# A change to a kernel

A Trainium2 kernel in Tile. Each change is traced through the code before it is run; then its result is given, and at the end why.

## The inputs

From the reference program:

~~~python
D_MODEL = 1024
BATCH = 1
SEQ = 256
DEPTH = 2
FOX_HEADS = 4
FOX_HEAD_DIM = 64
MOBA_HEADS = 4
MOBA_HEAD_DIM = 64
MOBA_BLOCK = 256
MOBA_TOPK = 3
MOBA_Q_CHUNK = 32
MLA_HEADS = 8
MLA_NOPE_DIM = 64
MLA_ROPE_DIM = 32
MLA_V_DIM = 64
MLA_Q_RANK = 256
MLA_KV_RANK = 128
ROPE_THETA = 10000.0
T5_BUCKETS = 32
T5_MAX_DISTANCE = 128
Q_BLOCK = 128
D_FF = -(-8 * D_MODEL // (3 * 256)) * 256
RMS_EPS = 1e-6
FOX_W = FOX_HEADS * FOX_HEAD_DIM
MOBA_W = MOBA_HEADS * MOBA_HEAD_DIM
MLA_W = MLA_HEADS * MLA_V_DIM
MIX_WIDTH = FOX_W + MOBA_W + MLA_W
IN_SIZES = (FOX_W, FOX_W, FOX_W, FOX_HEADS, MOBA_W, MOBA_W, MOBA_W, MLA_Q_RANK, MLA_KV_RANK, MLA_ROPE_DIM)
IN_WIDTH = 3 * FOX_W + FOX_HEADS + 3 * MOBA_W + MLA_Q_RANK + MLA_KV_RANK + MLA_ROPE_DIM
kernel_name = 'hybrid_fox_moba_mla_block'
_drawn_inputs = setup_inputs
def setup_inputs(seed: int = 0) -> dict:
    key = jax.random.key(seed)
    ks = jax.random.split(key, 20)
    f32 = jnp.float32
    def nrm(k, shape, scale):
        return jax.random.normal(k, shape, f32) * scale
    def gain(k, shape):
        return 1.0 + 0.1 * jax.random.normal(k, shape, f32)
    L = DEPTH
    return {
        'x': nrm(ks[0], (BATCH, SEQ, D_MODEL), 1.0),
        'c': nrm(ks[1], (BATCH, D_MODEL), 1.0),
        't5_table': nrm(ks[2], (T5_BUCKETS, MOBA_HEADS), 0.5),
        'w_ada': nrm(ks[3], (L, D_MODEL, 6 * D_MODEL), D_MODEL ** -0.5),
        'b_ada': nrm(ks[4], (L, 6 * D_MODEL), 0.02),
        'g_mix_pre': gain(ks[5], (L, D_MODEL)),
        'g_mix_post': gain(ks[6], (L, D_MODEL)),
        'w_in': nrm(ks[7], (L, D_MODEL, IN_WIDTH), D_MODEL ** -0.5),
        'b_forget': 2.0 + 0.5 * jax.random.normal(ks[8], (L, FOX_HEADS), f32),
        'g_q_lat': gain(ks[9], (L, MLA_Q_RANK)),
        'w_uq': nrm(ks[10], (L, MLA_Q_RANK, MLA_HEADS * (MLA_NOPE_DIM + MLA_ROPE_DIM)), MLA_Q_RANK ** -0.5),
        'g_kv_lat': gain(ks[11], (L, MLA_KV_RANK)),
        'w_ukv': nrm(ks[12], (L, MLA_KV_RANK, MLA_HEADS * (MLA_NOPE_DIM + MLA_V_DIM)), MLA_KV_RANK ** -0.5),
        'g_group': gain(ks[13], (L, MIX_WIDTH)),
        'w_out': nrm(ks[14], (L, MIX_WIDTH, D_MODEL), MIX_WIDTH ** -0.5),
        'g_ffn_pre': gain(ks[15], (L, D_MODEL)),
        'g_ffn_post': gain(ks[16], (L, D_MODEL)),
        'w_gate_up': nrm(ks[17], (L, D_MODEL, 2 * D_FF), D_MODEL ** -0.5),
        'w_down': nrm(ks[18], (L, D_FF, D_MODEL), D_FF ** -0.5),
    }
def setup_inputs(seed=0):
    import zlib
    import numpy as np
    out = dict(_drawn_inputs(seed))
    spreads = {}
    factors = {'g_q_lat': 3.483}
    for name, (base, spread) in spreads.items():
        noise = np.random.default_rng([zlib.crc32(name.encode()), seed]).standard_normal(out[name].shape)
        drawn = base * np.exp(spread * noise) if base else spread * noise
        out[name] = __import__('jax').numpy.asarray(drawn.astype(out[name].dtype))
    for name, factor in factors.items():
        out[name] = (out[name] * factor).astype(out[name].dtype)
    return out
~~~

## The kernel

This version passes the check below.

~~~python
import math
from contextlib import ExitStack
import concourse.bass as bass
import concourse.tile as tile
from concourse import mybir
from concourse._compat import with_exitstack
F32 = mybir.dt.float32
F32R = mybir.dt.float32r
AF = mybir.ActivationFunctionType
ALU = mybir.AluOpType
P = 128
L = 2
D = 1024
S = 256
KC = D // P
FF = 2816
NF = FF // P
EPS = 1e-6
NEG = -1.0e30
QSCALE = 96 ** -0.5
LOOKAHEAD = 3
LAG = 3
HEADF = 3
@with_exitstack
def block_kernel(ctx, tc, A, out):
    nc = tc.nc
    PE, DVE, ACT, POOL, SP = nc.tensor, nc.vector, nc.scalar, nc.gpsimd, nc.sync
    const = ctx.enter_context(tc.tile_pool(name="const", bufs=1))
    wpool = ctx.enter_context(tc.tile_pool(name="wpool", bufs=4))
    act = ctx.enter_context(tc.tile_pool(name="act", bufs=1))
    wk = ctx.enter_context(tc.tile_pool(name="wk", bufs=2))
    dram = ctx.enter_context(tc.tile_pool(name="dram", bufs=1, space=bass.MemoryType.DRAM))
    psum = ctx.enter_context(tc.tile_pool(name="psum", bufs=2, space=bass.MemoryType.PSUM))
    def pa(name, n=512):
        return psum.tile([P, n], F32, tag="pa", bufs=4, name=name)
    def pg(name, n=512):
        return psum.tile([P, n], F32, tag="pg", bufs=2, name=name)
    def pm(name, n=512):
        return psum.tile([P, n], F32, tag="pm", bufs=2, name=name)
    def mixer_order(l):
        va = [("a" if l == 0 else "b", l, j) for j in range(4)]
        vv = [("v1", l, 0), ("v1", l, 1), ("vm", l, 0)]
        o = va + vv if l == 0 else vv + va
        o += [("uq", l, 0), ("ukv", l, 0), ("qk", l, 0), ("qk", l, 1)]
        return o + [("out", l, j) for j in (2, 3, 0, 1)]
    def ffn_order(l):
        o = []
        for f in range(NF):
            o.append(("gu", l, f))
            if f % 2 == 1 and LAG <= f:
                o.append(("dn", l, (f - LAG) // 2))
        done = [j for k, _, j in o if k == "dn"]
        return o + [("dn", l, j) for j in range(len(done), NF // 2)]
    order = []
    for l in range(L):
        order += mixer_order(l) + ffn_order(l)
    where = {k: i for i, k in enumerate(order)}
    width = {"a": (896, 2), "v1": (876, 2), "ukv": (1024, 1)}
    ready = {}
    state = {"n": 0}
    def split(dst_h, dst_l, src):
        ACT.activation(dst_h, src, AF.Copy)
        DVE.tensor_tensor(dst_l, src, dst_h.bitcast(F32), op=ALU.subtract)
    def prep(key):
        kind, l, j = key
        step, nh = width.get(kind, (1024, 2))
        if kind == "v1" and j == 1:
            step, nh = 584, 1
        if kind == "b" and j == 1:
            nh = 1
        raw = wpool.tile([P, 2048], F32, tag="raw", bufs=3, name="raw_" + kind)
        src = A["w_" + kind]
        if kind == "v1":
            src = src[l, :, j * 1752:j * 1752 + step * nh]
        elif kind == "b":
            o = (0, 2048, 3072, 5120)[j]
            src = src[:, o:o + step * nh]
        else:
            src = src[j] if kind == "a" else src[l, j]
        SP.dma_start(raw[:, :step * nh], src)
        parts = []
        for u in range(nh):
            wh = wpool.tile([P, 1024], F32R, tag="wh", bufs=6, name="wh")
            wl = wpool.tile([P, 1024], F32R, tag="wl", bufs=6, name="wl")
            split(wh[:, :step], wl[:, :step], raw[:, u * step:(u + 1) * step])
            parts.append((wh[:, :step], wl[:, :step]))
        ready[key] = parts
    def weights(key):
        i = where[key]
        while state["n"] <= min(i + LOOKAHEAD, len(order) - 1):
            prep(order[state["n"]])
            state["n"] += 1
        return ready.pop(key)
    def mm3(ps, w, x, start, stop):
        PE.matmul(ps, w[0], x[1], start=start, stop=False)
        PE.matmul(ps, w[0], x[0], start=False, stop=False)
        PE.matmul(ps, w[1], x[0], start=False, stop=stop)
    def mm3t(ps, x, w, start, stop):
        PE.matmul(ps, x[1], w[0], start=start, stop=False)
        PE.matmul(ps, x[0], w[0], start=False, stop=False)
        PE.matmul(ps, x[0], w[1], start=False, stop=stop)
    first_set = ACT.preload_act_table_set("natural_log_exp_and_others")
    c_sb = const.tile([P, KC], F32, name="c_sb")
    SP.dma_start(c_sb, A["c"])
    x = const.tile([P, 2, D], F32, name="x")
    for t in range(2):
        ACT.dma_start(x[:, t, :], A["x"][:, t, :])
    consts = {}
    for n, w in (("ident", 128), ("tri", 128), ("mask", 256), ("qtab", 256), ("ktab", 128),
                 ("sel", 128), ("ones", 128)):
        consts[n] = const.tile([P, w], F32, name=n)
        ACT.dma_start(consts[n], A["k_" + n])
    ident, tri, mask, qtab, ktab, sel, ones = (consts[n] for n in (
        "ident", "tri", "mask", "qtab", "ktab", "sel", "ones"))
    cols = const.tile([P, L, 59], F32, name="cols")
    ACT.dma_start(cols, A["cols"])
    bfor = const.tile([P, L, 4], F32, name="bfor")
    ACT.dma_start(bfor, A["b_forget"][None, :, :].to_broadcast([P, L, 4]))
    mhalf = const.tile([P, 1], F32, name="mhalf")
    POOL.memset(mhalf, -0.5)
    zf = wk.tile([P, P], F32, tag="kt", bufs=2, name="zf")
    POOL.memset(zf, 0.0)
    zero = const.tile([P, P], F32R, name="zero")
    POOL.tensor_copy(zero, zf)
    epsc = const.tile([P, 1], F32, name="epsc")
    POOL.memset(epsc, EPS)
    ce = wk.tile([P, KC], F32, tag="ce", bufs=1, name="ce")
    ACT.activation(ce, c_sb, AF.Exp, scale=-1.0)
    DVE.tensor_scalar(ce, ce, 1.0, None, op0=ALU.add)
    cr = wk.tile([P, KC], F32, tag="cr", bufs=1, name="cr")
    DVE.reciprocal(cr, ce)
    DVE.tensor_tensor(cr, cr, c_sb, op=ALU.mult)
    crep = const.tile([P, KC, 32], F32, name="crep")
    DVE.tensor_copy(crep, cr[:, :, None].to_broadcast([P, KC, 32]))
    mobab = const.tile([P, 4, S], F32, name="mobab")
    def t5_bias():
        tab = wk.tile([32, 4], F32, tag="tab", bufs=1, name="tab")
        ACT.dma_start(tab, A["t5_table"])
        oneh = wk.tile([32, 512], F32, tag="xn", bufs=2, name="oneh")
        ACT.dma_start(oneh, A["k_onehot"])
        far = wk.tile([P, 512], F32, tag="xn", bufs=2, name="far")
        ACT.dma_start(far, A["k_far"][None, :].to_broadcast([P, 512]))
        scr = dram.tile([P, 4, 512], F32, name="scr")
        for h in range(4):
            tp = pg("tp")
            PE.matmul(tp, tab[:, h:h + 1].to_broadcast([32, P]), oneh, start=True, stop=True)
            band = wk.tile([P, 512], F32, tag="bg", bufs=2, name="band")
            DVE.tensor_tensor(band, tp, far, op=ALU.add)
            ACT.dma_start(scr[:, h, :], band)
        base = scr[:, :, :]
        toep = bass.AP(base.tensor, base.offset + 127, [[2047, P], [512, 4], [1, S]])
        ACT.dma_start(mobab, toep)
    def ada_chunk(l, j):
        raw = wpool.tile([P, KC, 256], F32, tag="ada", bufs=2, name="adaw")
        SP.dma_start(raw, A["w_ada"][l, j].rearrange("p (k c) -> p k c", k=KC))
        ps = pm("adap", 256)
        for kc in range(KC):
            g = kc % 4
            PE.matmul(ps[32 * g:32 * g + 32, :], crep[:, kc, :], raw[:, kc, :],
                      start=kc < 4, stop=kc >= 4, tile_position=(0, 32 * g))
        sb = wk.tile([P, 256], F32, tag="adasb", bufs=2, name="adasb")
        ACT.activation(sb, ps, AF.Copy)
        return sb
    def ada_scale(l, which, AB, kc):
        sb = ada_chunk(l, (0 if which == 0 else 12) + kc)
        ps = pm("adac", 256)
        for u in range(2):
            PE.transpose(ps[:, u * P:(u + 1) * P], sb[:, u * P:(u + 1) * P], ident)
        ab = AB[:, kc, :]
        DVE.tensor_reduce(ab, ps.rearrange("p (u g r) -> p u g r", u=2, g=4)[:, :, :, 0], op=ALU.add,
                          axis=mybir.AxisListType.X)
        o = which * 16 + 2 * kc
        DVE.tensor_tensor(ab, ab, cols[:, l, o:o + 2], op=ALU.add)
        gcol = 32 + which * 8 + kc
        DVE.scalar_tensor_tensor(ab[:, 1:2], ab[:, 1:2], 1.0, cols[:, l, gcol:gcol + 1],
                                 op0=ALU.add, op1=ALU.mult)
    def ada_gate(l, which, GP, j):
        sb = ada_chunk(l, (8 if which == 0 else 20) + j)
        ps = pm("adag", 256)
        PE.matmul(ps, sel, sb, start=True, stop=True)
        sl = slice(j * 256, (j + 1) * 256)
        bg = wk.tile([P, 2, 256], F32, tag="bg", bufs=2, name="bg")
        SP.dma_start(bg, A["bgate"][l, which, :, sl][None, :, :].to_broadcast([P, 2, 256]))
        DVE.tensor_tensor(GP[:, sl], ps, bg[:, 0, :], op=ALU.add)
        DVE.tensor_tensor(GP[:, sl], GP[:, sl], bg[:, 1, :], op=ALU.mult)
    ABs, GPs = {}, {}
    def gate_step(l, which, j):
        if j == 0:
            GPs[l, which] = act.tile([P, D], F32, tag="gp", bufs=1, name=f"gp{l}{which}")
        ada_gate(l, which, GPs[l, which], j)
    def scale_step(l, which, kc):
        if kc == 0:
            ABs[l, which] = act.tile([P, KC, 2], F32, tag="ab", bufs=3, name=f"ab{l}{which}")
        ada_scale(l, which, ABs[l, which], kc)
    def rstd_of(ms, extra=0.0):
        r = wk.tile([P, 1], F32, tag="rs1", bufs=4, name="rs1")
        DVE.tensor_scalar(r, ms, extra, EPS, op0=ALU.add, op1=ALU.add)
        POOL.tensor_tensor(r, r, mhalf, op=ALU.pow)
        return r
    def normed(t):
        ss = wk.tile([P, 1], F32, tag="ss", bufs=4, name="ss")
        xn = wk.tile([P, D], F32, tag="xn", bufs=2, name="xn")
        ACT.activation(xn, x[:, t, :], AF.Square, scale=1.0 / 32, accum_out=ss)
        r = rstd_of(ss)
        for n in range(2):
            sl = slice(n * 512, (n + 1) * 512)
            DVE.tensor_scalar(xn[:, sl], x[:, t, sl], r, None, op0=ALU.mult)
        return xn
    def modulate(dH, dL, src, ab):
        n = src.shape[-1]
        v = wk.tile([P, S], F32, tag="hv", bufs=2, name="hv")[:, :n]
        ACT.activation(v, src, AF.Identity, bias=ab[:, 0:1], scale=ab[:, 1:2])
        DVE.tensor_copy(dH, v)
        DVE.tensor_tensor(dL, v, dH.bitcast(F32), op=ALU.subtract)
    def pre_norm(AB, hH, hL, t):
        xn = normed(t)
        ts_ = slice(t * P, (t + 1) * P)
        for half in range(2):
            tp = pm("xT")
            for q in range(4):
                kc = half * 4 + q
                PE.transpose(tp[:, q * P:(q + 1) * P], xn[:, kc * P:(kc + 1) * P], ident)
            for q in range(4):
                kc = half * 4 + q
                modulate(hH[:, kc, ts_], hL[:, kc, ts_], tp[:, q * P:(q + 1) * P], AB[:, kc, :])
    def new_h(name):
        hH = act.tile([P, KC, S], F32R, tag="hH", bufs=1, name=name + "H")
        hL = act.tile([P, KC, S], F32R, tag="hL", bufs=1, name=name + "L")
        return hH, hL
    def post_norm(y, GP, t):
        s2 = wk.tile([P, 2], F32, tag="s2", bufs=4, name="s2")
        yg = wk.tile([P, D], F32, tag="xn", bufs=2, name="yg")
        junk = wk.tile([P, D], F32, tag="xn", bufs=2, name="junk2")
        for n in range(2):
            sl = slice(n * 512, (n + 1) * 512)
            ACT.activation(junk[:, sl], y[n], AF.Square, scale=1.0 / 32, accum_out=s2[:, n:n + 1])
            DVE.tensor_tensor(yg[:, sl], y[n], GP[:, sl], op=ALU.mult)
        r = rstd_of(s2[:, 0:1], s2[:, 1:2])
        for n in range(2):
            sl = slice(n * 512, (n + 1) * 512)
            DVE.scalar_tensor_tensor(x[:, t, sl], yg[:, sl], r, x[:, t, sl], op0=ALU.mult, op1=ALU.add)
    def rstd_bc(sq, n, name, after=None):
        ps = pm("st", S)
        PE.matmul(ps, ones, sq, start=True, stop=True)
        t = wk.tile([P, S], F32, tag="lnv", bufs=2, name=name)
        i = ACT.activation(t, ps, AF.Ln, bias=epsc, scale=1.0 / n)
        ACT.activation(t, t, AF.Exp, scale=-0.5)
        if after is not None:
            order_after(i, after)
        return t
    def order_after(inst, first):
        tc.add_manual_dep(inst.ins, first.ins.name,
                          mybir.DependencyInfo(mybir.DependencyClass.NoSync, mybir.DependencyReason.DATA),
                          reason="activation tables")
    def softmax(s, b0, b1):
        e = wk.tile([P, 384], F32, tag="e", bufs=3, name="e")
        mx = wk.tile([P, 2], F32, tag="mx", bufs=4, name="mx")
        DVE.tensor_tensor_reduce(out=e[:, 0:P], in0=s[:, 0:P], in1=b0, op0=ALU.add, op1=ALU.max,
                                 scale=1.0, scalar=-3.0e38, accum_out=mx[:, 0:1])
        DVE.tensor_tensor_reduce(out=e[:, P:3 * P], in0=s[:, P:3 * P], in1=b1, op0=ALU.add, op1=ALU.max,
                                 scale=1.0, scalar=-3.0e38, accum_out=mx[:, 1:2])
        nm = wk.tile([P, 2], F32, tag="nm", bufs=4, name="nm")
        DVE.tensor_scalar(nm, mx, -1.0, None, op0=ALU.mult)
        sm = wk.tile([P, 2], F32, tag="sm", bufs=4, name="sm")
        ACT.activation(e[:, 0:P], e[:, 0:P], AF.Exp, bias=nm[:, 0:1], accum_out=sm[:, 0:1])
        ACT.activation(e[:, P:3 * P], e[:, P:3 * P], AF.Exp, bias=nm[:, 1:2], accum_out=sm[:, 1:2])
        ri = wk.tile([P, 2], F32, tag="ri", bufs=4, name="ri")
        DVE.reciprocal(ri, sm)
        DVE.tensor_scalar(e[:, 0:P], e[:, 0:P], ri[:, 0:1], None, op0=ALU.mult)
        DVE.tensor_scalar(e[:, P:3 * P], e[:, P:3 * P], ri[:, 1:2], None, op0=ALU.mult)
        return e
    def pv(e, o, lo, v0, v1):
        pt = pg("pt")
        for i in range(3):
            PE.transpose(pt[:, i * P:(i + 1) * P], e[:, i * P:(i + 1) * P], ident)
        pts = wk.tile([P, 384], F32, tag="pts", bufs=2, name="pts")
        ACT.activation(pts, pt[:, :384], AF.Copy)
        tp = (0, lo)
        PE.matmul(o[lo:lo + 64, 0:P], v0, pts[:, 0:P], start=True, stop=True, tile_position=tp)
        PE.matmul(o[lo:lo + 64, P:S], v0, pts[:, P:S], start=True, stop=False, tile_position=tp)
        PE.matmul(o[lo:lo + 64, P:S], v1, pts[:, S:384], start=False, stop=True, tile_position=tp)
    def scores(s, q, k, tp):
        kw = {} if tp is None else {"tile_position": tp}
        PE.matmul(s[:, 0:P], q[:, 0:P], k[:, 0:P], start=True, stop=True, **kw)
        PE.matmul(s[:, P:3 * P], q[:, P:S], k, start=True, stop=True, **kw)
    def group(l, kc0, n, pairs, oH, oL, name, fill):
        oT = wk.tile([P, len(pairs), S], F32, tag=f"oT{len(pairs)}", bufs=1, name=name)
        acc = wk.tile([P, S], F32, tag="sq", bufs=3, name="acc")
        for j, f in enumerate(pairs):
            o = pm("o", S)
            f(o)
            DVE.tensor_copy(oT[:, j, :], o)
            sq = acc if j == 0 else wk.tile([P, S], F32, tag="sq", bufs=3, name="osq")
            ACT.activation(sq, o, AF.Square)
            if j:
                DVE.tensor_tensor(acc, acc, sq, op=ALU.add)
            fill()
        r = rstd_bc(acc, n, name + "r")
        for j in range(len(pairs)):
            gc = cols[:, l, 51 + kc0 + j:52 + kc0 + j]
            v = wk.tile([P, S], F32, tag="ov", bufs=2, name="ov")
            DVE.scalar_tensor_tensor(v, oT[:, j, :], gc, r, op0=ALU.mult, op1=ALU.mult)
            split(oH[:, kc0 + j, :], oL[:, kc0 + j, :], v)
    def fproj(ps, w, h):
        wh, wl = (t.rearrange("p (k c) -> p k c", k=KC) for t in w)
        for kc in range(KC):
            mm3(ps, (wh[:, kc, :], wl[:, kc, :]), (h[0][:, kc, :], h[1][:, kc, :]), kc == 0, kc == KC - 1)
    def values(l):
        w1 = []
        for j, ns in ((0, (3, 3)), (1, (2,))):
            for part, n in zip(weights(("v1", l, j)), ns):
                for q in range(n):
                    w1.append(tuple(t[:, q * 292:(q + 1) * 292] for t in part))
        w2 = []
        for part in weights(("vm", l, 0)):
            for q in range(4):
                w2.append(tuple(t[:, q * 256:(q + 1) * 256] for t in part))
        return w1, w2
    def value_proj(w, h, t):
        n = w[0][0].shape[-1]
        ps = pa("vps")
        ts_ = slice(t * P, (t + 1) * P)
        for kc in range(KC):
            mm3t(ps[:, :n], (h[0][:, kc, ts_], h[1][:, kc, ts_]), w[kc], kc == 0, kc == KC - 1)
        return ps
    def mixer(l, h, prepare, fill, after):
        cq, ckv, qf, kf = None, None, None, None
        vf = act.tile([P, 2, 256], F32, tag="vf", name="vf")
        vm = act.tile([P, 2, 256], F32, tag="vm", name="vm")
        z = act.tile([P, 2, 4], F32, tag="z", name="z")
        kt = [None, None]
        def after_v1(ps, t):
            ACT.activation(vf[:, t, :], ps[:, 0:256], AF.Copy)
            DVE.tensor_tensor(z[:, t, :], ps[:, 256:260], bfor[:, l, :], op=ALU.add)
            ka = wk.tile([P, 2, 32], F32, tag="ka", bufs=2, name="ka")
            DVE.tensor_tensor(ka[:, 0, :], ps[:, 260:292], ktab[:, t * 64:t * 64 + 32], op=ALU.mult)
            DVE.tensor_tensor(ka[:, 1, 0:16], ps[:, 276:292], ktab[:, t * 64 + 32:t * 64 + 48], op=ALU.mult)
            DVE.tensor_tensor(ka[:, 1, 16:32], ps[:, 260:276], ktab[:, t * 64 + 48:t * 64 + 64], op=ALU.mult)
            kt[t] = wk.tile([P, 4, 32], F32, tag="kt", bufs=2, name="kt")
            DVE.tensor_tensor(kt[t], ka[:, 0:1, :].to_broadcast([P, 4, 32]),
                              ka[:, 1:2, :].to_broadcast([P, 4, 32]), op=ALU.add)
        def after_vm(ps, t):
            ACT.activation(vm[:, t, :], ps[:, 0:256], AF.Copy)
        def phase_v(ts):
            w1, w2 = vw
            for t in ts:
                after_v1(value_proj(w1, h, t), t)
                after_vm(value_proj(w2, h, t), t)
        def phase_a():
            ps = [pa(n) for n in ("cq", "ckv", "qf", "kf")]
            slots = [(ps[0], 0), (ps[0], 1), (ps[1], 0), (ps[2], 0), (ps[2], 1), (ps[3], 0), (ps[3], 1)]
            for kc in range(KC):
                prepare(kc)
                if kc % 2 == 0:
                    w = weights(("a", l, kc // 2))
                wh, wl = w[kc % 2]
                if kc == 0:
                    for i in (0, 2, 3):
                        PE.matmul(ps[i], zero, wh[:, 0:512], start=True, stop=False)
                for i, (b, u) in enumerate(slots):
                    c = slice(i * P, (i + 1) * P)
                    mm3(b[:, u * S:(u + 1) * S], (wh[:, c], wl[:, c]), (h[0][:, kc, :], h[1][:, kc, :]),
                        kc == 0 and b is ps[1], kc == KC - 1 and b is ps[1])
                if kc == KC - 1:
                    for i in (0, 2, 3):
                        PE.matmul(ps[i], zero, wh[:, 0:512], start=False, stop=True)
            return ps
        def phase_f():
            ps = [pa(n) for n in ("cq", "ckv", "qf", "kf")]
            for j, n in enumerate((2, 1, 2, 2)):
                w = weights(("b", l, j))
                for u in range(n):
                    fproj(ps[j][:, u * S:(u + 1) * S], w[u], h)
            return ps
        if l == 0:
            cq, ckv, qf, kf = phase_a()
        else:
            vw = values(l)
            for t in range(2):
                prepare(t)
                phase_v([t])
            cq, ckv, qf, kf = phase_f()
        acc = wk.tile([P, S], F32, tag="sq", bufs=3, name="acq")
        sq = wk.tile([P, S], F32, tag="sq", bufs=3, name="scq")
        ACT.activation(acc, cq[:, 0:S], AF.Square)
        ACT.activation(sq, cq[:, S:2 * S], AF.Square)
        DVE.tensor_tensor(acc, acc, sq, op=ALU.add)
        sqk = wk.tile([P, S], F32, tag="sq", bufs=3, name="sqk")
        ACT.activation(sqk, ckv[:, 0:S], AF.Square)
        rk = rstd_bc(sqk, 128, "rk", after)
        kvH = act.tile([P, S], F32R, tag="kvH", name="kvH")
        kvL = act.tile([P, S], F32R, tag="kvL", name="kvL")
        v = wk.tile([P, S], F32, tag="ov", bufs=2, name="ckvn")
        DVE.scalar_tensor_tensor(v, ckv[:, 0:S], cols[:, l, 50:51], rk, op0=ALU.mult, op1=ALU.mult)
        split(kvH, kvL, v)
        cqH = act.tile([P, 2, S], F32R, tag="cqH", name="cqH")
        cqL = act.tile([P, 2, S], F32R, tag="cqL", name="cqL")
        for u in range(2):
            v = wk.tile([P, S], F32, tag="ov", bufs=2, name="cqv")
            DVE.tensor_scalar(v, cq[:, u * S:(u + 1) * S], cols[:, l, 48 + u:49 + u], None, op0=ALU.mult)
            split(cqH[:, u, :], cqL[:, u, :], v)
        rq = rstd_bc(acc, 256, "rq", after)
        qt = act.tile([P, S], F32, tag="qt", name="qt")
        DVE.tensor_tensor(qt, qtab, rq, op=ALU.mult)
        def qk_out(ps, i, j):
            t = act.tile([P, 2, S], F32, tag=f"qk{i}{j}", name=f"qk{i}{j}")
            ACT.activation(t, ps.rearrange("p (u s) -> p u s", u=2), AF.Copy, scale=0.125 if j == 0 else 1.0)
            return t
        qkf = [qk_out(qf, 0, 0), qk_out(kf, 0, 1)]
        if l == 0:
            vw = values(l)
            phase_v(range(2))
        kx = act.tile([P, 8, S], F32, tag="kx", name="kx")
        kp = pm("kp", S)
        for t in range(2):
            PE.transpose(kp[:, t * P:(t + 1) * P], kt[t].rearrange("p a b -> p (a b)"), ident)
        for b in range(2):
            ACT.activation(kx[64:P, 2 * b:2 * b + 2, :], kp[64:P, None, :].to_broadcast([64, 2, S]), AF.Copy)
        za = wk.tile([P, 2, 4], F32, tag="za", bufs=1, name="za")
        i0 = ACT.activation(za, z, AF.Abs)
        i1 = ACT.activation(za, za, AF.Exp, scale=-1.0)
        if after is not None:
            order_after(i1, after)
        ACT.activation(za, za, AF.Ln, bias=1.0)
        DVE.tensor_scalar(z, z, -1.0, 0.0, op0=ALU.mult, op1=ALU.max)
        nl = act.tile([P, 2, 4], F32, tag="nl", name="nl")
        DVE.tensor_tensor(nl, z, za, op=ALU.add)
        gq = pm("gq", 8)
        PE.matmul(gq[:, 0:4], tri, nl[:, 0, :], start=True, stop=True)
        PE.matmul(gq[:, 4:8], ones, nl[:, 0, :], start=True, stop=False)
        PE.matmul(gq[:, 4:8], tri, nl[:, 1, :], start=False, stop=True)
        gqs = act.tile([P, 8], F32, tag="gqs", name="gqs")
        DVE.tensor_copy(gqs, gq)
        foxb = act.tile([P, 4, 384], F32, tag="foxb", name="foxb")
        for hd in range(4):
            gk = pm("gk", S)
            n0 = nl[:, 0, hd:hd + 1].to_broadcast([P, P])
            n1 = nl[:, 1, hd:hd + 1].to_broadcast([P, P])
            PE.matmul(gk[:, 0:P], n0, tri, start=True, stop=True)
            PE.matmul(gk[:, P:S], n0, ones, start=True, stop=False)
            PE.matmul(gk[:, P:S], n1, tri, start=False, stop=True)
            DVE.scalar_tensor_tensor(foxb[:, hd, 0:P], gk[:, 0:P], gqs[:, hd:hd + 1], mask[:, P:S],
                                     op0=ALU.subtract, op1=ALU.add)
            DVE.scalar_tensor_tensor(foxb[:, hd, P:384], gk, gqs[:, 4 + hd:5 + hd], mask,
                                     op0=ALU.subtract, op1=ALU.add)
        wuq = weights(("uq", l, 0))
        wukv = weights(("ukv", l, 0))[0]
        vc = act.tile([P, 2, 512], F32, tag="vc", name="vc")
        for t in range(2):
            ps = pa("vcp")
            ts_ = slice(t * P, (t + 1) * P)
            mm3t(ps, (kvH[:, ts_], kvL[:, ts_]), (wukv[0][:, 512:1024], wukv[1][:, 512:1024]), True, True)
            ACT.activation(vc[:, t, :], ps, AF.Copy)
        def mla_pair(hp):
            def f(o):
                ps = pa("kn", S)
                b = 2 * (hp % 2)
                c = slice(hp * P, (hp + 1) * P)
                mm3(ps, (wukv[0][:, c], wukv[1][:, c]), (kvH, kvL), True, True)
                for u in range(2):
                    ACT.activation(kx[0:64, b + u, :], ps[u * 64:(u + 1) * 64, :], AF.Copy)
                qp = pa("qp")
                qx = wk.tile([P, 2, S], F32, tag="qx", bufs=2, name="qx")
                for u in range(2):
                    c = slice((2 * hp + u) * P, (2 * hp + u + 1) * P)
                    for kc in range(2):
                        mm3(qp[:, u * S:(u + 1) * S], (wuq[kc][0][:, c], wuq[kc][1][:, c]),
                            (cqH[:, kc, :], cqL[:, kc, :]), kc == 0, kc == 1)
                DVE.tensor_tensor(qx, qp.rearrange("p (u s) -> p u s", u=2),
                                  qt[:, None, :].to_broadcast([P, 2, S]), op=ALU.mult)
                es = []
                for u in range(2):
                    s = pa("s")
                    scores(s, qx[:, u, :], kx[:, b + u, :], None)
                    es.append(softmax(s, mask[:, P:S], mask))
                for u in range(2):
                    hd = 2 * hp + u
                    pv(es[u], o, 64 * u, vc[:, 0, hd * 64:(hd + 1) * 64], vc[:, 1, hd * 64:(hd + 1) * 64])
            return f
        oH, oL = new_h(f"o{l}")
        group(l, 4, 512, [mla_pair(hp) for hp in range(4)], oH, oL, "oc", fill)
        def head_pair(qk, v, b0, b1, hp):
            def f(o):
                ss = [pa("s") for u in range(2)]
                for u in range(2):
                    r = slice(64 * u, 64 * u + 64)
                    scores(ss[u], qk[0][r, hp, :], qk[1][r, hp, :], (64 * u, 0))
                es = [softmax(ss[u], b0(2 * hp + u), b1(2 * hp + u)) for u in range(2)]
                for u in range(2):
                    hd = 2 * hp + u
                    pv(es[u], o, 64 * u, v[:, 0, hd * 64:(hd + 1) * 64], v[:, 1, hd * 64:(hd + 1) * 64])
            return f
        qkm = []
        for j in range(2):
            w = weights(("qk", l, j))
            ps = pa("qkp")
            for u in range(2):
                fproj(ps[:, u * S:(u + 1) * S], w[u], h)
            qkm.append(qk_out(ps, 1, j))
        def fox():
            group(l, 0, 256, [head_pair(qkf, vf, lambda d: foxb[:, d, 0:P], lambda d: foxb[:, d, P:384], hp)
                              for hp in range(2)], oH, oL, "of", fill)
        def moba():
            group(l, 2, 256, [head_pair(qkm, vm, lambda d: mobab[:, d, P:S], lambda d: mobab[:, d, :], hp)
                              for hp in range(2)], oH, oL, "om", fill)
        fox()
        ws = {}
        ys = [[None, None], [None, None]]
        def out_step(t, kc):
            if kc // 2 not in ws:
                ws[kc // 2] = weights(("out", l, kc // 2))
            if ys[t][0] is None:
                ys[t] = [pa("y") for n in range(2)]
            wu = ws[kc // 2][kc % 2]
            ts_ = slice(t * P, (t + 1) * P)
            for n in range(2):
                ns = slice(n * 512, (n + 1) * 512)
                mm3t(ys[t][n], (oH[:, kc, ts_], oL[:, kc, ts_]), (wu[0][:, ns], wu[1][:, ns]),
                     kc == 4, kc == 3)
        moba()
        for kc in (4, 5, 6, 7, 0, 1):
            out_step(0, kc)
        for kc in (4, 5):
            out_step(1, kc)
        for kc in (2, 3):
            out_step(0, kc)
        for kc in (6, 7, 0, 1, 2, 3):
            out_step(1, kc)
        return ys
    def ffn(l, hH, hL, norm, fill):
        hid = act.tile([P, 4, 2, S], F32R, tag="kx", name="hid")
        ys = [[None, None], [None, None]]
        guw = {}
        def up_tokens(f, t):
            if f not in guw:
                guw[f] = weights(("gu", l, f))
            ts_ = slice(t * P, (t + 1) * P)
            ps = pg("gut")
            for kc in range(KC):
                c = slice(kc % 4 * 256, (kc % 4 + 1) * 256)
                wh, wl = guw[f][kc // 4]
                mm3t(ps[:, :256], (hH[:, kc, ts_], hL[:, kc, ts_]), (wh[:, c], wl[:, c]), kc == 0, kc == KC - 1)
            sg = wk.tile([P, S], F32, tag="hv", bufs=2, name="sgt")
            ACT.activation(sg[:, :P], ps[:, 0:P], AF.Silu)
            hv = wk.tile([P, S], F32, tag="ov", bufs=2, name="fft")
            DVE.tensor_tensor(hv[:, :P], sg[:, :P], ps[:, P:2 * P], op=ALU.mult)
            tp = pm("hT", P)
            PE.transpose(tp, hv[:, :P], ident)
            fH, fL = hid[:, f % 4, 0, ts_], hid[:, f % 4, 1, ts_]
            split(fH, fL, tp)
        def up(f):
            w = weights(("gu", l, f))
            ps = pg("gu")
            for u in range(2):
                fproj(ps[:, u * S:(u + 1) * S], w[u], (hH, hL))
            sg = wk.tile([P, S], F32, tag="hv", bufs=2, name="sg")
            last["silu"] = ACT.activation(sg, ps[:, 0:S], AF.Silu)
            hv = wk.tile([P, S], F32, tag="ov", bufs=2, name="ffv")
            DVE.tensor_tensor(hv, sg, ps[:, S:2 * S], op=ALU.mult)
            split(hid[:, f % 4, 0, :], hid[:, f % 4, 1, :], hv)
        def down(f, w, t):
            if ys[t][0] is None:
                ys[t] = [pa("y") for n in range(2)]
            ts_ = slice(t * P, (t + 1) * P)
            for n in range(2):
                ns = slice(n * 512, (n + 1) * 512)
                mm3t(ys[t][n], (hid[:, f % 4, 0, ts_], hid[:, f % 4, 1, ts_]), (w[0][:, ns], w[1][:, ns]),
                     f == 0, f == NF - 1)
        for t in range(2):
            norm(t)
            for f in range(HEADF):
                up_tokens(f, t)
        nd = 0
        for f in range(NF):
            if f >= HEADF:
                up(f)
                fill(f)
            if f % 2 == 1 and f >= LAG:
                w = weights(("dn", l, nd))
                for g in (2 * nd, 2 * nd + 1):
                    for t in range(2):
                        down(g, w[g % 2], t)
                nd += 1
        rest = {j: weights(("dn", l, j)) for j in range(nd, NF // 2)}
        for t in range(2):
            for j in range(nd, NF // 2):
                for g in (2 * j, 2 * j + 1):
                    down(g, rest[j][g % 2], t)
        return ys
    todo = []
    last = {}
    def fill(n=1):
        for _ in range(n):
            if todo:
                f, *a = todo.pop(0)
                f(*a)
    after = None
    for l in range(L):
        h = new_h(f"h{l}a")
        if l == 0:
            xn = [normed(t) for t in range(2)]
            def prepare(kc, h=h, xn=xn):
                scale_step(0, 0, kc)
                tp = pg("xT0", S)
                for t in range(2):
                    PE.transpose(tp[:, t * P:(t + 1) * P], xn[t][:, kc * P:(kc + 1) * P], ident)
                modulate(h[0][:, kc, :], h[1][:, kc, :], tp, ABs[0, 0][:, kc, :])
                if kc == 7:
                    t5_bias()
        else:
            def prepare(t, h=h, l=l):
                pre_norm(ABs[l, 0], h[0], h[1], t)
        todo += [(gate_step, l, 0, j) for j in range(4)] + [(scale_step, l, 1, j) for j in range(KC)]
        ys = mixer(l, h, prepare, fill, after)
        fill(len(todo))
        h = new_h(f"h{l}f")
        def norm(t, l=l, h=h, ys=ys):
            post_norm(ys[t], GPs[l, 0], t)
            pre_norm(ABs[l, 1], h[0], h[1], t)
        todo += [(gate_step, l, 1, j) for j in range(4)]
        if l + 1 < L:
            todo += [(scale_step, l + 1, 0, j) for j in range(KC)]
        ys = ffn(l, *h, norm, lambda f: fill(1) if f >= 4 else None)
        fill(len(todo))
        if l + 1 < L:
            after = ACT.preload_act_table_set("natural_log_exp_and_others")
            order_after(after, last["silu"])
        for t in range(2):
            post_norm(ys[t], GPs[l, 1], t)
            if l == L - 1:
                SP.dma_start(out[t], x[:, t, :])
def _bucket(n):
    import numpy as np
    n = np.maximum(n, 0)
    nf = np.maximum(n, 16).astype(np.float32)
    large = 16 + (np.log(nf / np.float32(16)) / np.float32(math.log(8.0)) * np.float32(16)).astype(np.int32)
    return np.where(n < 16, n, np.minimum(large, 31))
def _constants():
    import numpy as np
    f = np.float32
    p = np.arange(P)
    j = np.arange(S)
    out = {}
    out["k_ident"] = np.eye(P, dtype=f)
    out["k_tri"] = (p[:, None] <= p[None, :]).astype(f)
    out["k_ones"] = np.ones((P, P), f)
    out["k_mask"] = np.where(j[None, :] <= P + p[:, None], 0.0, NEG).astype(f)
    sel = np.zeros((P, P), f)
    sel[::32] = 1.0
    out["k_sel"] = sel
    half = 16
    inv = (1.0 / (f(10000.0) ** (np.arange(half, dtype=f) / f(half)))).astype(f)
    ang = np.arange(S, dtype=f)[None, :] * inv[:, None]
    cos, sin = np.cos(ang).astype(f), np.sin(ang).astype(f)
    cos2 = np.concatenate([cos, cos])
    sin2 = np.concatenate([-sin, sin])
    out["k_qtab"] = (np.concatenate([np.ones((64, S), f), cos2, sin2]) * QSCALE).astype(f)
    out["k_ktab"] = np.concatenate([cos2, sin2]).T.reshape(2, P, 64).transpose(1, 0, 2).reshape(P, P)
    dist = 255 - np.arange(512)
    oneh = np.zeros((32, 512), f)
    b = _bucket(dist)
    for m in range(512):
        if dist[m] >= 0:
            oneh[b[m], m] = 1.0
    out["k_onehot"] = oneh
    out["k_far"] = np.where(dist >= 0, 0.0, NEG).astype(f)
    return {k: np.ascontiguousarray(v) for k, v in out.items()}
def _layout(inputs):
    import numpy as np
    g = {k: np.asarray(v) for k, v in inputs.items()}
    o = {}
    o["x"] = g["x"][0].reshape(2, P, D).transpose(1, 0, 2)
    o["c"] = g["c"][0].reshape(KC, P).T
    o["t5_table"] = g["t5_table"]
    o["b_forget"] = g["b_forget"]
    def kchunks(w):
        l, k, n = w.shape
        return w.reshape(l, k // P, P, n).transpose(0, 2, 1, 3)
    ada = kchunks(g["w_ada"])
    parts = [ada[..., i * D:(i + 1) * D] for i in range(6)]
    ch = []
    for s, c, gt in ((0, 1, 2), (3, 4, 5)):
        for kc in range(KC):
            k = slice(kc * P, (kc + 1) * P)
            ch.append(np.concatenate([parts[s][..., k], parts[c][..., k]], axis=-1))
        for j in range(4):
            ch.append(parts[gt][..., j * 256:(j + 1) * 256])
    o["w_ada"] = np.stack(ch, axis=1).reshape(L, 24, P, 2048)
    w = kchunks(g["w_in"])
    sizes = [256, 256, 256, 4, 256, 256, 256, 256, 128, 32]
    offs = np.cumsum([0] + sizes)
    names = ["qf", "kf", "vf", "f", "qm", "km", "vm", "cq", "ckv", "kr"]
    cols = {n: w[..., offs[i]:offs[i + 1]] for i, n in enumerate(names)}
    def units(t):
        l, p, k, n = t.shape
        return t.reshape(l, p, k, n // P, P).transpose(0, 1, 3, 2, 4).reshape(l, p, -1)
    a = np.concatenate([cols[n] for n in ("cq", "ckv", "qf", "kf")], axis=-1)
    o["w_a"] = a[0].reshape(P, 4, 1792).transpose(1, 0, 2)
    o["w_b"] = units(a)[1]
    o["w_v1"] = np.concatenate([cols["vf"], cols["f"], cols["kr"]], axis=-1).reshape(L, P, -1)
    o["w_vm"] = cols["vm"].reshape(L, 1, P, -1)
    o["w_qk"] = np.stack([units(cols[n]) for n in ("qm", "km")], axis=1)
    uq = kchunks(g["w_uq"]).reshape(L, P, 2, 8, 96)
    rot = uq[..., 64:]
    uq = np.concatenate([uq, rot[..., 16:], rot[..., :16]], axis=-1)
    o["w_uq"] = uq.reshape(L, 1, P, 2048)
    ukv = g["w_ukv"].reshape(L, P, 8, 2, 64).transpose(0, 1, 3, 2, 4)
    o["w_ukv"] = ukv.reshape(L, 1, P, 1024)
    o["w_out"] = kchunks(g["w_out"]).reshape(L, P, 4, 2048).transpose(0, 2, 1, 3)
    gu = kchunks(g["w_gate_up"]).reshape(L, P, KC, 2, NF, P)
    o["w_gu"] = np.concatenate([gu[:, :, :, :, :HEADF].transpose(0, 4, 1, 2, 3, 5).reshape(L, -1, P, 2048),
                                gu[:, :, :, :, HEADF:].transpose(0, 4, 1, 3, 2, 5).reshape(L, -1, P, 2048)], axis=1)
    o["w_dn"] = kchunks(g["w_down"]).reshape(L, P, NF // 2, 2048).transpose(0, 2, 1, 3)
    def col(v):
        return v.reshape(L, -1, P).transpose(2, 0, 1)
    b = g["b_ada"].reshape(L, 6, D)
    def pair(u, v):
        return np.stack([col(u), col(v)], axis=-1).reshape(P, L, -1)
    o["cols"] = np.concatenate([pair(b[:, 0], b[:, 1]), pair(b[:, 3], b[:, 4]),
                                col(g["g_mix_pre"]), col(g["g_ffn_pre"]), col(g["g_q_lat"]),
                                col(g["g_kv_lat"]), col(g["g_group"])], axis=2)
    o["bgate"] = np.stack([np.stack([b[:, 2], g["g_mix_post"]], axis=1),
                           np.stack([b[:, 5], g["g_ffn_post"]], axis=1)], axis=1)
    return o
def kernel(**inputs):
    import numpy as _np
    import concourse.bacc as _bacc
    from concourse.bass_utils import run_bass_kernel_spmd as _run
    data = _layout(inputs)
    data.update(_constants())
    nc = _bacc.Bacc("TRN2", target_bir_lowering=False, num_devices=1)
    arrays, args = {}, {}
    for name, a in data.items():
        a = _np.ascontiguousarray(a)
        arrays[f"in_{name}_dram"] = a
        args[name] = nc.dram_tensor(f"in_{name}_dram", a.shape, mybir.dt.from_np(a.dtype), kind="ExternalInput").ap()
    out = nc.dram_tensor("out_0_dram", (2, P, D), F32, kind="ExternalOutput").ap()
    with tile.TileContext(nc) as tc:
        block_kernel(tc, args, out)
    r = _run(nc, [arrays], core_ids=[0])
    return r.results[0]["out_0_dram"].reshape(1, S, D)
~~~

## The check

Each version is built for the chip and then run in the instruction-level simulator with its race detector on. The run must end, and the outputs must be finite and agree with the reference within bounds. A version can fail by a data race, a semaphore race, a deadlock, NaN or inf, wrong values, a read of memory that it has not written, or a refusal by the build. The simulator fills memory that was never written with NaN and refuses most reads of bytes that still belong to an earlier tile. Tile gives a tile its slot at its first write; tiles of one tag take their slots in the order in which the code first writes them, while other ready work may be reordered; a deadlock over slots is found when the kernel is built.

## Change 1, to the kernel above

~~~diff
--- before.py
+++ after.py
@@ -38,7 +38,7 @@
     def pm(name, n=512):
         return psum.tile([P, n], F32, tag="pm", bufs=2, name=name)
     def mixer_order(l):
-        va = [("a" if l == 0 else "b", l, j) for j in range(4)]
+        va = [("a", l, j) for j in range(KC)] if l == 0 else [("b", l, j) for j in range(4)]
         vv = [("v1", l, 0), ("v1", l, 1), ("vm", l, 0)]
         o = va + vv if l == 0 else vv + va
         o += [("uq", l, 0), ("ukv", l, 0), ("qk", l, 0), ("qk", l, 1)]
@@ -55,7 +55,7 @@
     for l in range(L):
         order += mixer_order(l) + ffn_order(l)
     where = {k: i for i, k in enumerate(order)}
-    width = {"a": (896, 2), "v1": (876, 2), "ukv": (1024, 1)}
+    width = {"a": (896, 1), "v1": (876, 2), "ukv": (1024, 1)}
     ready = {}
     state = {"n": 0}
     def split(dst_h, dst_l, src):
@@ -87,7 +87,8 @@
         ready[key] = parts
     def weights(key):
         i = where[key]
-        while state["n"] <= min(i + LOOKAHEAD, len(order) - 1):
+        ahead = 0 if key[0] == "a" else LOOKAHEAD
+        while state["n"] <= min(i + ahead, len(order) - 1):
             prep(order[state["n"]])
             state["n"] += 1
         return ready.pop(key)
@@ -100,22 +101,18 @@
         PE.matmul(ps, x[0], w[0], start=False, stop=False)
         PE.matmul(ps, x[0], w[1], start=False, stop=stop)
     first_set = ACT.preload_act_table_set("natural_log_exp_and_others")
-    c_sb = const.tile([P, KC], F32, name="c_sb")
-    SP.dma_start(c_sb, A["c"])
+    first = const.tile([P, 254], F32, name="first")
+    SP.dma_start(first, A["first"])
+    c_sb = first[:, 0:8]
+    cols = first[:, 8:126].rearrange("p (l n) -> p l n", l=L)
+    ident = first[:, 126:254]
     x = const.tile([P, 2, D], F32, name="x")
     for t in range(2):
-        ACT.dma_start(x[:, t, :], A["x"][:, t, :])
-    consts = {}
-    for n, w in (("ident", 128), ("tri", 128), ("mask", 256), ("qtab", 256), ("ktab", 128),
-                 ("sel", 128), ("ones", 128)):
-        consts[n] = const.tile([P, w], F32, name=n)
-        ACT.dma_start(consts[n], A["k_" + n])
-    ident, tri, mask, qtab, ktab, sel, ones = (consts[n] for n in (
-        "ident", "tri", "mask", "qtab", "ktab", "sel", "ones"))
-    cols = const.tile([P, L, 59], F32, name="cols")
-    ACT.dma_start(cols, A["cols"])
+        SP.dma_start(x[:, t, :], A["x"][:, t, :])
+    shp = const.tile([P, 1024], F32, name="shp")
+    tri, sel, ones, ktab = (shp[:, i * P:(i + 1) * P] for i in range(4))
+    mask, qtab = (shp[:, 512 + i * S:512 + (i + 1) * S] for i in range(2))
     bfor = const.tile([P, L, 4], F32, name="bfor")
-    ACT.dma_start(bfor, A["b_forget"][None, :, :].to_broadcast([P, L, 4]))
     mhalf = const.tile([P, 1], F32, name="mhalf")
     POOL.memset(mhalf, -0.5)
     zf = wk.tile([P, P], F32, tag="kt", bufs=2, name="zf")
@@ -134,25 +131,33 @@
     DVE.tensor_copy(crep, cr[:, :, None].to_broadcast([P, KC, 32]))
     mobab = const.tile([P, 4, S], F32, name="mobab")
     def t5_bias():
+        SP.dma_start(shp, A["shapes"])
+        SP.dma_start(bfor, A["b_forget"][None, :, :].to_broadcast([P, L, 4]))
         tab = wk.tile([32, 4], F32, tag="tab", bufs=1, name="tab")
-        ACT.dma_start(tab, A["t5_table"])
+        SP.dma_start(tab, A["t5_table"])
         oneh = wk.tile([32, 512], F32, tag="xn", bufs=2, name="oneh")
-        ACT.dma_start(oneh, A["k_onehot"])
+        SP.dma_start(oneh, A["k_onehot"])
         far = wk.tile([P, 512], F32, tag="xn", bufs=2, name="far")
-        ACT.dma_start(far, A["k_far"][None, :].to_broadcast([P, 512]))
+        SP.dma_start(far, A["k_far"][None, :].to_broadcast([P, 512]))
         scr = dram.tile([P, 4, 512], F32, name="scr")
         for h in range(4):
             tp = pg("tp")
             PE.matmul(tp, tab[:, h:h + 1].to_broadcast([32, P]), oneh, start=True, stop=True)
             band = wk.tile([P, 512], F32, tag="bg", bufs=2, name="band")
             DVE.tensor_tensor(band, tp, far, op=ALU.add)
-            ACT.dma_start(scr[:, h, :], band)
+            SP.dma_start(scr[:, h, :], band)
         base = scr[:, :, :]
         toep = bass.AP(base.tensor, base.offset + 127, [[2047, P], [512, 4], [1, S]])
-        ACT.dma_start(mobab, toep)
-    def ada_chunk(l, j):
+        SP.dma_start(mobab, toep)
+    def ada_chunk(l, j, vector):
         raw = wpool.tile([P, KC, 256], F32, tag="ada", bufs=2, name="adaw")
         SP.dma_start(raw, A["w_ada"][l, j].rearrange("p (k c) -> p k c", k=KC))
+        if vector:
+            sb = wk.tile([P, 256], F32, tag="adasb", bufs=2, name="adasb")
+            DVE.tensor_scalar(sb, raw[:, 0, :], crep[:, 0, 0:1], None, op0=ALU.mult)
+            for kc in range(1, KC):
+                DVE.scalar_tensor_tensor(sb, raw[:, kc, :], crep[:, kc, 0:1], sb, op0=ALU.mult, op1=ALU.add)
+            return sb
         ps = pm("adap", 256)
         for kc in range(KC):
             g = kc % 4
@@ -161,37 +166,42 @@
         sb = wk.tile([P, 256], F32, tag="adasb", bufs=2, name="adasb")
         ACT.activation(sb, ps, AF.Copy)
         return sb
-    def ada_scale(l, which, AB, kc):
-        sb = ada_chunk(l, (0 if which == 0 else 12) + kc)
+    def ada_scale(l, which, AB, kc, vector):
+        sb = ada_chunk(l, (0 if which == 0 else 12) + kc, vector)
         ps = pm("adac", 256)
-        for u in range(2):
-            PE.transpose(ps[:, u * P:(u + 1) * P], sb[:, u * P:(u + 1) * P], ident)
         ab = AB[:, kc, :]
-        DVE.tensor_reduce(ab, ps.rearrange("p (u g r) -> p u g r", u=2, g=4)[:, :, :, 0], op=ALU.add,
-                          axis=mybir.AxisListType.X)
         o = which * 16 + 2 * kc
-        DVE.tensor_tensor(ab, ab, cols[:, l, o:o + 2], op=ALU.add)
+        if vector:
+            for u in range(2):
+                PE.matmul(ps[:, u:u + 1], sb[:, u * P:(u + 1) * P], ones[:, 0:1], start=True, stop=True)
+            DVE.tensor_tensor(ab, ps[:, 0:2], cols[:, l, o:o + 2], op=ALU.add)
+        else:
+            for u in range(2):
+                PE.transpose(ps[:, u * P:(u + 1) * P], sb[:, u * P:(u + 1) * P], ident)
+            DVE.tensor_reduce(ab, ps.rearrange("p (u g r) -> p u g r", u=2, g=4)[:, :, :, 0], op=ALU.add,
+                              axis=mybir.AxisListType.X)
+            DVE.tensor_tensor(ab, ab, cols[:, l, o:o + 2], op=ALU.add)
         gcol = 32 + which * 8 + kc
         DVE.scalar_tensor_tensor(ab[:, 1:2], ab[:, 1:2], 1.0, cols[:, l, gcol:gcol + 1],
                                  op0=ALU.add, op1=ALU.mult)
-    def ada_gate(l, which, GP, j):
-        sb = ada_chunk(l, (8 if which == 0 else 20) + j)
+    def ada_gate(l, which, GP, j, vector):
+        sb = ada_chunk(l, (8 if which == 0 else 20) + j, vector)
         ps = pm("adag", 256)
-        PE.matmul(ps, sel, sb, start=True, stop=True)
+        PE.matmul(ps, ones if vector else sel, sb, start=True, stop=True)
         sl = slice(j * 256, (j + 1) * 256)
         bg = wk.tile([P, 2, 256], F32, tag="bg", bufs=2, name="bg")
         SP.dma_start(bg, A["bgate"][l, which, :, sl][None, :, :].to_broadcast([P, 2, 256]))
         DVE.tensor_tensor(GP[:, sl], ps, bg[:, 0, :], op=ALU.add)
         DVE.tensor_tensor(GP[:, sl], GP[:, sl], bg[:, 1, :], op=ALU.mult)
     ABs, GPs = {}, {}
-    def gate_step(l, which, j):
+    def gate_step(l, which, j, vector=False):
         if j == 0:
             GPs[l, which] = act.tile([P, D], F32, tag="gp", bufs=1, name=f"gp{l}{which}")
-        ada_gate(l, which, GPs[l, which], j)
-    def scale_step(l, which, kc):
+        ada_gate(l, which, GPs[l, which], j, vector)
+    def scale_step(l, which, kc, vector=False):
         if kc == 0:
             ABs[l, which] = act.tile([P, KC, 2], F32, tag="ab", bufs=3, name=f"ab{l}{which}")
-        ada_scale(l, which, ABs[l, which], kc)
+        ada_scale(l, which, ABs[l, which], kc, vector)
     def rstd_of(ms, extra=0.0):
         r = wk.tile([P, 1], F32, tag="rs1", bufs=4, name="rs1")
         DVE.tensor_scalar(r, ms, extra, EPS, op0=ALU.add, op1=ALU.add)
@@ -351,9 +361,7 @@
             slots = [(ps[0], 0), (ps[0], 1), (ps[1], 0), (ps[2], 0), (ps[2], 1), (ps[3], 0), (ps[3], 1)]
             for kc in range(KC):
                 prepare(kc)
-                if kc % 2 == 0:
-                    w = weights(("a", l, kc // 2))
-                wh, wl = w[kc % 2]
+                wh, wl = weights(("a", l, kc))[0]
                 if kc == 0:
                     for i in (0, 2, 3):
                         PE.matmul(ps[i], zero, wh[:, 0:512], start=True, stop=False)
@@ -443,6 +451,7 @@
                                      op0=ALU.subtract, op1=ALU.add)
             DVE.scalar_tensor_tensor(foxb[:, hd, P:384], gk, gqs[:, 4 + hd:5 + hd], mask,
                                      op0=ALU.subtract, op1=ALU.add)
+        fill(2)
         wuq = weights(("uq", l, 0))
         wukv = weights(("ukv", l, 0))[0]
         vc = act.tile([P, 2, 512], F32, tag="vc", name="vc")
@@ -478,7 +487,7 @@
                     pv(es[u], o, 64 * u, vc[:, 0, hd * 64:(hd + 1) * 64], vc[:, 1, hd * 64:(hd + 1) * 64])
             return f
         oH, oL = new_h(f"o{l}")
-        group(l, 4, 512, [mla_pair(hp) for hp in range(4)], oH, oL, "oc", fill)
+        group(l, 4, 512, [mla_pair(hp) for hp in range(4)], oH, oL, "oc", lambda: fill(2))
         def head_pair(qk, v, b0, b1, hp):
             def f(o):
                 ss = [pa("s") for u in range(2)]
@@ -605,7 +614,7 @@
                 for t in range(2):
                     PE.transpose(tp[:, t * P:(t + 1) * P], xn[t][:, kc * P:(kc + 1) * P], ident)
                 modulate(h[0][:, kc, :], h[1][:, kc, :], tp, ABs[0, 0][:, kc, :])
-                if kc == 7:
+                if kc == 4:
                     t5_bias()
         else:
             def prepare(t, h=h, l=l):
@@ -617,9 +626,9 @@
         def norm(t, l=l, h=h, ys=ys):
             post_norm(ys[t], GPs[l, 0], t)
             pre_norm(ABs[l, 1], h[0], h[1], t)
-        todo += [(gate_step, l, 1, j) for j in range(4)]
+        todo += [(gate_step, l, 1, j, True) for j in range(4)]
         if l + 1 < L:
-            todo += [(scale_step, l + 1, 0, j) for j in range(KC)]
+            todo += [(scale_step, l + 1, 0, j, True) for j in range(KC)]
         ys = ffn(l, *h, norm, lambda f: fill(1) if f >= 4 else None)
         fill(len(todo))
         if l + 1 < L:
@@ -641,7 +650,6 @@
     p = np.arange(P)
     j = np.arange(S)
     out = {}
-    out["k_ident"] = np.eye(P, dtype=f)
     out["k_tri"] = (p[:, None] <= p[None, :]).astype(f)
     out["k_ones"] = np.ones((P, P), f)
     out["k_mask"] = np.where(j[None, :] <= P + p[:, None], 0.0, NEG).astype(f)
@@ -664,13 +672,14 @@
             oneh[b[m], m] = 1.0
     out["k_onehot"] = oneh
     out["k_far"] = np.where(dist >= 0, 0.0, NEG).astype(f)
-    return {k: np.ascontiguousarray(v) for k, v in out.items()}
+    shapes = np.concatenate([out.pop(k) for k in ("k_tri", "k_sel", "k_ones", "k_ktab", "k_mask", "k_qtab")], axis=1)
+    out["shapes"] = shapes
+    return out
 def _layout(inputs):
     import numpy as np
     g = {k: np.asarray(v) for k, v in inputs.items()}
     o = {}
     o["x"] = g["x"][0].reshape(2, P, D).transpose(1, 0, 2)
-    o["c"] = g["c"][0].reshape(KC, P).T
     o["t5_table"] = g["t5_table"]
     o["b_forget"] = g["b_forget"]
     def kchunks(w):
@@ -695,7 +704,7 @@
         l, p, k, n = t.shape
         return t.reshape(l, p, k, n // P, P).transpose(0, 1, 3, 2, 4).reshape(l, p, -1)
     a = np.concatenate([cols[n] for n in ("cq", "ckv", "qf", "kf")], axis=-1)
-    o["w_a"] = a[0].reshape(P, 4, 1792).transpose(1, 0, 2)
+    o["w_a"] = a[0].transpose(1, 0, 2)
     o["w_b"] = units(a)[1]
     o["w_v1"] = np.concatenate([cols["vf"], cols["f"], cols["kr"]], axis=-1).reshape(L, P, -1)
     o["w_vm"] = cols["vm"].reshape(L, 1, P, -1)
@@ -716,9 +725,11 @@
     b = g["b_ada"].reshape(L, 6, D)
     def pair(u, v):
         return np.stack([col(u), col(v)], axis=-1).reshape(P, L, -1)
-    o["cols"] = np.concatenate([pair(b[:, 0], b[:, 1]), pair(b[:, 3], b[:, 4]),
+    cols = np.concatenate([pair(b[:, 0], b[:, 1]), pair(b[:, 3], b[:, 4]),
                                 col(g["g_mix_pre"]), col(g["g_ffn_pre"]), col(g["g_q_lat"]),
                                 col(g["g_kv_lat"]), col(g["g_group"])], axis=2)
+    o["first"] = np.concatenate([g["c"][0].reshape(KC, P).T, cols.reshape(P, -1), np.eye(P, dtype=np.float32)],
+                                axis=1)
     o["bgate"] = np.stack([np.stack([b[:, 2], g["g_mix_post"]], axis=1),
                            np.stack([b[:, 5], g["g_ffn_post"]], axis=1)], axis=1)
     return o
~~~

### Trace

1. Hunks in order.
- `mixer_order`, `width`: key "a" becomes eight entries of one 896-wide part (tags raw, wh, wl).
- `weights`: lookahead 0 for "a", else 3.
- Constants: one tile `first` [P,254] holds `c_sb`, `cols`, `ident`; one tile `shp` [P,1024] holds `tri, sel, ones, ktab, mask, qtab`; x loads move to the SP queue.
- `t5_bias`: loads `shp` and `bfor`; its DMAs move from ACT to SP. It uses tags tab, xn, bg, pg and DRAM `scr`.
- `ada_chunk`, `ada_scale`, `ada_gate`: a `vector` branch on DVE (tags ada, adasb, pm, bg).
- `phase_a`: one weight key per kc.
- Mixer: `fill(2)` after foxb, and `lambda: fill(2)` in the MLA group.
- `prepare` for layer 0: `t5_bias()` at kc 4 instead of 7.
- `todo`: the FFN steps pass `True`.
- Host: `first`, `shapes`, `w_a` packed anew.

2. Weight packing. `a[0]` is [128, 8, 896], and `a[0].transpose(1, 0, 2)` gives [8, 128, 896]. `src[j]` is [128, 896]; step·nh = 896·1, matching `raw[:, :896]`. Trip kc=0 prepares only ("a",0,0); kc=4 only ("a",0,4); kc=7 only ("a",0,7), after which `state["n"]` is 8. `values(0)` then asks index 8 and prepares 8..11: 2+1+2+2 = 7 wh parts against 6 buffers. The seventh, uq's second part, needs the first v1 part released, and the v1 products do not read uq. That closes. `phase_a` takes `[0]`, the sole part, and the slices up to 7·128 = 896 fit.

3. Packed constants. `first` is 8 + 2·59 + 128 = 254 columns. `cols` is [P, 2, 59] from `pair` 16+16, then 8+8+2+1+8 = 59 per layer, so `cols.reshape(P, -1)` agrees with `"p (l n) -> p l n"`. `shapes` is 128·4 + 256·2 = 1024, in the order tri, sel, ones, ktab, mask, qtab, as the slices expect. No remaining code reads `A["c"]`, `A["cols"]` or `A["k_ident"]`. Closed by the counts.

4. Who writes `shp` before its first read? The write stands in `t5_bias`, traced at kc 4. Reads before it would be `scale_step(0, 0, kc)` for kc 0..4, which has vector False and reads `ident` and `cols`, both in `first`. `normed` uses `mhalf`, and `pre_norm` is not called for layer 0. First readers are `rstd_bc` (`ones`), the `qt` product (`qtab`) and `after_v1` (`ktab`, `bfor`), all traced after `phase_a`. Program order gives the write first.

5. Does the earlier `t5_bias()` get slots? Tag xn has `bufs=2`. In layer 0, `xn = [normed(t) for t in range(2)]` writes two tiles of tag xn, xn[0] and xn[1], filling both slots. Each prepare(kc) reads both: `PE.transpose(tp[:, t * P:(t + 1) * P], xn[t][:, kc * P:(kc + 1) * P], ident)`. The last reads are at kc=7.

In the old code `t5_bias` ran after the kc=7 transposes, so `oneh` and `far` took the slots once those transposes had run. Now, at kc=4, `oneh` (third xn tile) is traced while reads of xn[0] at kc 5, 6 and 7 are still to come. A slot is released only after all accessors of the old tile. So `SP.dma_start(oneh, A["k_onehot"])` needs the transposes of kc=5, 6 and 7 first.

6. Can those transposes go ahead of the oneh load by reordering? The loads of `adaw` for kc=5 use other tags and could be moved up, so the SP order alone need not block. The transposes write `tp = pg("xT0", S)`, tag pg, `bufs=2`. The first-write order of tag pg is then xT0(kc 0), …, xT0(kc 4), tp(h 0), tp(h 1), tp(h 2), tp(h 3), xT0(kc 5), xT0(kc 6), xT0(kc 7). Tiles of one tag are first written in code order, so xT0(kc 5) must come after tp(h 0..3).

Tile tp(h 0) is first written by `PE.matmul(tp, tab[:, h:h + 1].to_broadcast([32, P]), oneh, ...)`, which reads `oneh`.

7. The cycle: the oneh load waits for release of xn[0]; that release waits for the kc=5 transpose; that transpose's destination waits behind tp(h 0) in tag pg; tp(h 0) waits for `oneh`. Could another slot of either tag break it? The two xn slots are held by xn[0] and xn[1], both read at kc=5..7, so freeing either needs the same transposes. In pg a free slot may exist after xT0(kc 3) is modulated, but the order of first writes within the tag still puts tp(h 0) ahead of xT0(kc 5). `far` needs the second xn slot and is stuck the same way. The cycle holds on every schedule.

8. Remaining places, briefly. The vector branch: `scalar_tensor_tensor(sb, raw[:, kc, :], crep[:, kc, 0:1], sb, ...)` takes SBUF fp32 inputs from partition 0, with the scalar [P,1]. Summing partitions with `ones[:, 0:1]` gives ps[:, 0] for shift and ps[:, 1] for scale; `start=True` on column 1 clears bits, not data, and column 0 is complete by then. The tensor_tensor reads one PSUM operand. `ones` as lhsT sums every partition for the gate, which suits a sum already taken over kc.

9. `fill(2)` after foxb pops gate_step entries from the 12 in `todo`: 2 + 4·2 = 10 are gone after the MLA group, and the rest follow in fox and moba. `gp` is allocated by j=0 first, with `bufs=1`. In layer 1 the previous gp's readers, `post_norm(ys[t], GPs[l, 1], t)`, are traced before the mixer. The tiles adasb, bg and pm cycle without needing a later step. No second fault.

10. Weighing: the arithmetic, packing and vector path look sound, so wrong values or a race are not the first failure. The slot cycle between tags xn and pg, made by moving `t5_bias()` to `kc == 4`, is certain and is met while the kernel is being scheduled, before any instruction runs. The forecast is a deadlock over slots reported by the build.

Verdict before the run: it deadlocks (chance of passing: 3 in 100).

### Result

The version deadlocked.

~~~text
DeadlockException: Deadlock detected!
Tile oneh_368 (needed by I-369, InstDMACopy from kernel.py::139) is waiting for a slot of tag 'xn' of pool 'wk' (bufs=2); all of that tag's slots are held by xn_100, xn_108.
Tile vps_674 (needed by I-675, InstMatmult from kernel.py::100) is waiting for a slot of tag 'pa' of pool 'psum' (bufs=4); all of that tag's slots are held by ckv_119, cq_118, kf_121, qf_120.
Tile wh_640 (needed by I-642, InstActivation from kernel.py::62) is waiting for a slot of tag 'wh' (without tag= or offset=, a tile's tag is its name) of pool 'wpool' (bufs=6); all of that tag's slots are held by wh_449, wh_502, wh_555, wh_624, wh_628, wh_634.
Tile raw_qk_664 (needed by I-665, InstDMACopy from kernel.py::80) is waiting for a slot of tag 'raw' of pool 'wpool' (bufs=3); all of that tag's slots are held by raw_ukv_658, raw_uq_648, raw_vm_638.
Tile adaw_984 (needed by I-985, InstDMACopy from kernel.py::154) is waiting for a slot of tag 'ada' of pool 'wpool' (bufs=2); all of that tag's slots are held by adaw_837, adaw_856.
If the tiles on a line above must be live at the same time, raise bufs= for their tag or give some of them another tag.
  line 749, in kernel: with tile.TileContext(nc) as tc:
~~~

## Trying a fix

Steps 5 to 7 found this fault: `oneh_368` is the third tile of tag xn, and `xn_100` and `xn_108` are the two normed tiles. The lines for `vps_674`, `wh_640`, `raw_qk_664` and `adaw_984` follow from it. `oneh` and `far` need slots outside xn.

~~~diff
--- before.py
+++ after.py
@@ -136,7 +136,7 @@
         tab = wk.tile([32, 4], F32, tag="tab", bufs=1, name="tab")
         SP.dma_start(tab, A["t5_table"])
-        oneh = wk.tile([32, 512], F32, tag="xn", bufs=2, name="oneh")
+        oneh = wk.tile([32, 512], F32, tag="oT4", bufs=1, name="oneh")
         SP.dma_start(oneh, A["k_onehot"])
-        far = wk.tile([P, 512], F32, tag="xn", bufs=2, name="far")
+        far = wk.tile([P, 512], F32, tag="oT2", bufs=1, name="far")
         SP.dma_start(far, A["k_far"][None, :].to_broadcast([P, 512]))
         scr = dram.tile([P, 4, 512], F32, name="scr")
~~~

`group` first writes tags oT4 and oT2 after `phase_a`, so both slots are free at kc 4 and the two loads no longer wait for `xn`. The tiles need 2048 bytes per partition, within 4096 for oT4 and exactly 2048 for oT2, so no space is added. The four bias matmuls and adds release them before the first group. A second fault in the vector branch or the packed constants could still show, but the counts there close. Chance of passing: 87 in 100.

The patched version passed the check.

The run confirms that the patched version builds and passes, which was simulated and not run on a chip. The patch cures the cycle and keeps `t5_bias()` at `kc == 4`. The added order is small: the first writes of oT4 and oT2 now wait for the readers of `oneh` and `far`. No part of the change is given up. The vector branch and the packed constants passed only as part of the whole.

## Why change 1 failed

Two rules from the check's text decide the case: tiles of one tag are first written in the order in which the code writes them, and a deadlock over slots is found when the kernel is built. The message shows the xn side; no line of it names tag `pg`, so that half rests on the first rule. In the first kernel, `if kc == 7:` protected these lines, because every transpose that reads xn stood before the call.

On a chip. The build stops while the instructions are being ordered, so no program exists and nothing reaches a chip.

The trace in hindsight. The forecast was right, and steps 5 to 7 decided it. The message confirms the holders of `xn`. The `pg` half follows from the order rule and the code; the patch leaves tag `pg` as it was, takes `oneh` and `far` off `xn`, and the build then succeeds, which agrees with the cycle as traced. Step 9 is false at "the rest follow in fox and moba": 12 - 10 leaves 2, and the two `fill()` calls of the fox group take both, so moba finds none. That does not touch the verdict. Step 4 is false at "`pre_norm` is not called for layer 0": `norm` calls it in layer 0's FFN, but that is traced after the `shp` load, so the step's conclusion stands. Step 9's "No second fault" and the vector path of step 8 agree with the patched version, which keeps both and passes. Step 2 stopped its count at index 11; later calls in `values` prepare ukv and the first qk entry too.

To carry over. When a call that allocates tiles is moved earlier into a loop, check for each of its tags whether the slots are held by tiles that later trips still read, and whether another shared tag orders those trips' writes after the call's own tiles.
